# A change to a kernel

A Trainium2 kernel in Tile. Each change is traced through the code before it is run; then its result is given, and at the end why.

## The inputs

From the reference program:

~~~python
D_MODEL = 1024
BATCH = 1
SEQ = 512
DEPTH = 1
D_MIX = D_MODEL
HEAD_DIM = 64
SB_HEADS = 8
SB_WIDTH = SB_HEADS * HEAD_DIM
SG_HEADS = 8
SG_WIDTH = SG_HEADS * HEAD_DIM
D_IN = 3 * SB_WIDTH + 2 * SG_WIDTH
CHUNK = 128
Q_BLOCK = 128
N_GROUPS = 4
EXPERTS_PER_GROUP = 8
TOP_K = 2
D_EXPERT = 512
EPS = 1e-6
kernel_name = "hymba_style_stickbreak_sgmlp_hiermoe"
_drawn_inputs = setup_inputs
def setup_inputs(seed: int = 0) -> dict:
    key = jax.random.key(seed)
    ks = jax.random.split(key, 20)
    f32 = jnp.float32
    nrm = lambda k, shape, s: jax.random.normal(k, shape, f32) * s
    gain = lambda k, shape: 1.0 + 0.02 * jax.random.normal(k, shape, f32)
    L, G, E = DEPTH, N_GROUPS, EXPERTS_PER_GROUP
    return {
        "x": jax.random.normal(ks[0], (BATCH, SEQ, D_MODEL), f32),
        "attn_norm_g": gain(ks[1], (L, D_MODEL)),
        "w_in": nrm(ks[2], (L, D_MODEL, D_IN), D_MODEL ** -0.5),
        "sg_norm_g": gain(ks[3], (L, SG_WIDTH)),
        "w_spatial": nrm(ks[4], (L, SG_HEADS, CHUNK, CHUNK), CHUNK ** -0.5),
        "b_spatial": gain(ks[5], (L, SG_HEADS, CHUNK)),
        "sb_out_norm_g": gain(ks[6], (L, SB_WIDTH)),
        "sg_out_norm_g": gain(ks[7], (L, SG_WIDTH)),
        "w_out": nrm(ks[8], (L, D_MIX, D_MODEL), D_MIX ** -0.5),
        "ffn_norm_g": gain(ks[9], (L, D_MODEL)),
        "w_router_group": nrm(ks[10], (L, D_MODEL, G), D_MODEL ** -0.5),
        "b_router_group": nrm(ks[11], (L, G), 0.01),
        "w_router_expert": nrm(ks[12], (L, G, D_MODEL, E), D_MODEL ** -0.5),
        "b_router_expert": nrm(ks[13], (L, G, E), 0.01),
        "w_gate": nrm(ks[14], (L, G, E, D_MODEL, D_EXPERT), D_MODEL ** -0.5),
        "w_up": nrm(ks[15], (L, G, E, D_MODEL, D_EXPERT), D_MODEL ** -0.5),
        "w_down": nrm(ks[16], (L, G, E, D_EXPERT, D_MODEL), D_EXPERT ** -0.5),
        "final_norm_g": gain(ks[17], (D_MODEL,)),
    }
def setup_inputs(seed=0):
    import zlib
    import numpy as np
    out = dict(_drawn_inputs(seed))
    spreads = {}
    factors = {'sg_norm_g': 5.018,
     'b_spatial': 3.899,
     'sb_out_norm_g': 3.166,
     'sg_out_norm_g': 4.167,
     'ffn_norm_g': 3.012,
     'b_router_group': 4.4,
     'b_router_expert': 4.963,
     'final_norm_g': 2.876}
    for name, (base, spread) in spreads.items():
        noise = np.random.default_rng([zlib.crc32(name.encode()), seed]).standard_normal(out[name].shape)
        drawn = base * np.exp(spread * noise) if base else spread * noise
        out[name] = __import__('jax').numpy.asarray(drawn.astype(out[name].dtype))
    for name, factor in factors.items():
        out[name] = (out[name] * factor).astype(out[name].dtype)
    return out
~~~

## The kernel

This version passes the check below. Parts that the changes do not touch are left out, as marked.

~~~python
from contextlib import ExitStack
import concourse.bass as bass
import concourse.tile as tile
from concourse import mybir
from concourse.masks import make_identity
from concourse._compat import with_exitstack
F32 = mybir.dt.float32
F32R = mybir.dt.float32r
BF = mybir.dt.bfloat16
I32 = mybir.dt.int32
AF = mybir.ActivationFunctionType
OP = mybir.AluOpType
AX = mybir.AxisListType
ET = mybir.EngineType
PS = bass.MemoryType.PSUM
DR = bass.MemoryType.DRAM
P = 128
T = 512
NCH = 4
D = 1024
KD = 8
NH = 8
E = 32
F = 512
EPS = 1e-6
BIG = 1.0e30
SLOTS = 96
# ... lines 28 to 31 left out
PAD = 4096.0
NRB = 2
NP = 2
E0 = 0
GUU = (0, 1)
NRC = 0
NSB = 8
NYB = 3
CB = 1
EV = (0, 1)
SPL = (0, 0, 1, 1, 2, 3, 4, 5, 5, 6, 7, 8, 9, 9, 9, 9, 9, 9)
POOLP = ((0, 2), (0, 2), (0,))
@with_exitstack
def layer_kernel(ctx, tc, xr, xT, gT, w_inT, w_inR, sgg, wsT, bsp, sbg, sog, w_out, ffp, ffg, wr, br,
# ... lines 46 to 48 left out
    def bcast(ap2d, cols):
        return bass.AP(tensor=ap2d.tensor, offset=ap2d.offset, ap=[[0, P], [1, cols]])
    per = ctx.enter_context(tc.tile_pool(name="per", bufs=1))
    split = ctx.enter_context(tc.tile_pool(name="split", bufs=NSB))
    splits = [split] * NSB
    ringa = ctx.enter_context(tc.tile_pool(name="ringa", bufs=2))
    dram = ctx.enter_context(tc.tile_pool(name="dram", bufs=1, space=DR))
    h = per.tile([P, NCH, D], F32, name="h")
    xn_d = dram.tile([T, D], F32, name="xn_d")
    def raw_tile(name, pool=None):
        return (pool or ringa).tile([P, 4096], F32, tag="raw", name=name)
    def next_split():
        splits.append(splits.pop(0))
        return splits[-1]
    def more_splits(n, name, at):
        pool = ctx.enter_context(tc.tile_pool(name=name, bufs=n, side="right"))
        splits[at:at] = [pool] * n
    def split_piece(src, name, pool=False):
        hi, lo = (next_split().tile(list(src.shape), F32R, tag="hi", name=f"{i}_{name}") for i in ("hi", "lo"))
        nc.scalar.copy(hi, src)
        if pool:
            nc.gpsimd.tensor_tensor(lo, src, hi.bitcast(F32), op=OP.subtract)
        else:
            nc.vector.tensor_tensor(lo, src, hi.bitcast(F32), op=OP.subtract)
        return hi, lo
    def mm3(ps, l, r, first, last):
        (lh, ll), (rh, rl) = l, r
        nc.tensor.matmul(ps, lh, rh, start=first, stop=False)
        nc.tensor.matmul(ps, lh, rl, start=False, stop=False)
        nc.tensor.matmul(ps, ll, rh, start=False, stop=last)
    fea_s, feb_s, xtp = ExitStack(), ExitStack(), ExitStack()
    fea = fea_s.enter_context(tc.tile_pool(name="fea", bufs=1))
    fec = fea_s.enter_context(tc.tile_pool(name="fec", bufs=1))
    feb = feb_s.enter_context(tc.tile_pool(name="feb", bufs=1))
    xt = xtp.enter_context(tc.tile_pool(name="xtp", bufs=1, side="right")).tile([P, KD, T], F32, name="xt")
    gTs = per.tile([P, KD], F32, name="gTs")
    wqk = [raw_tile("wqk0").rearrange("p (b k c) -> p b k c", b=4, k=KD), None, None]
    wrow = [None, None]
    def load_wT(t_, i):
        dma(wqk[t_][:, i], w_inT[:, t_ * 4 + i])
# ... lines 89 to 96 left out
    def load_wR(i):
        wrow[i] = raw_tile(f"wr{i}").rearrange("p (k c) -> p k c", k=KD)
        for k in range(0, KD, 2):
            dma(wrow[i][:, k:k + 2], w_inR[:, i, k:k + 2])
# ... lines 101 to 104 left out
    identf = per.tile([P, P], F32, name="identf")
    make_identity(nc, identf)
    jp = feb.tile([P, P], I32, name="jp")
    nc.gpsimd.iota(jp, pattern=[[1, P]], base=0, channel_multiplier=-1)
    mhalf = per.tile([P, NCH], F32, name="mhalf")
    nc.gpsimd.memset(mhalf, -0.5)
    slotf = per.tile([P, P], F32, name="slotf")
    nc.gpsimd.iota(slotf, pattern=[[1, P]], base=0, channel_multiplier=0, allow_small_or_imprecise_dtypes=True)
    second = per.tile([P, 1], F32, name="second")
    sec = feb.tile([P, P], F32, name="sec")
    nc.gpsimd.iota(sec, pattern=[[1, SL2], [0, 2]], base=R0, channel_multiplier=0,
                   allow_small_or_imprecise_dtypes=True)
    nc.vector.scalar_tensor_tensor(sec, sec, 1.0, identf, op0=OP.mult, op1=OP.mult, accum_out=second)
    tlocf = per.tile([P, 1], F32, name="tlocf")
    nc.gpsimd.iota(tlocf, pattern=[[0, 1]], base=0, channel_multiplier=1, allow_small_or_imprecise_dtypes=True)
    nc.vector.tensor_tensor(second, second, tlocf, op=OP.subtract)
    codes = per.tile([P, NCH], F32, name="codes")
    nc.gpsimd.iota(codes, pattern=[[1, NCH]], base=-32, channel_multiplier=0, allow_small_or_imprecise_dtypes=True)
    tokc = per.tile([P, NCH], F32, name="tokc")
    nc.gpsimd.iota(tokc, pattern=[[P, NCH]], base=-int(PAD), channel_multiplier=1, allow_small_or_imprecise_dtypes=True)
    desc = per.tile([P, 32], F32, name="desc")
    nc.gpsimd.iota(desc, pattern=[[-1, 32]], base=32, channel_multiplier=0, allow_small_or_imprecise_dtypes=True)
    def rsqrt(dst, ms, n, add=EPS):
        nc.vector.tensor_scalar(ms, ms, add, None, op0=OP.add)
        nc.gpsimd.tensor_tensor(dst, ms, mhalf[:, :n], op=OP.pow)
    xhi = fea.tile([P, KD, T], F32R, tag="mh", name="xhi")
    xlo = fea.tile([P, KD, T], F32R, tag="ml", name="xlo")
    def split_T(t_, i):
        return split_piece(wqk[t_][:, i], f"w{t_}_{i}")
# ... lines 134 to 139 left out
    identb = feb.tile([P, P], BF, name="identb")
    nc.vector.tensor_copy(identb, identf)
    ucum = feb.tile([P, P], F32R, name="ucum")
    nc.vector.tensor_scalar(ucum, jp, 0.0, -1.0, op0=OP.is_le, op1=OP.mult)
    mones = feb.tile([P, P], F32R, name="mones")
    nc.vector.tensor_scalar(mones, jp, 0.0, -1.0, op0=OP.mult, op1=OP.add)
    cmask = feb.tile([P, P], BF, name="cmask")
    nc.vector.tensor_scalar(cmask, jp, 0.0, -BIG, op0=OP.is_le, op1=OP.mult)
    sggs = per.tile([P, NCH], F32, name="sggs")
    sbgs = per.tile([P, NCH], F32, name="sbgs")
    sogs = per.tile([P, NCH], F32, name="sogs")
    for t_, s_ in ((sggs, sgg), (sbgs, sbg), (sogs, sog)):
        dma(t_, s_)
    ms1 = per.tile([P, NCH], F32, name="ms1")
    rs1 = per.tile([P, NCH], F32, name="rs1")
    vgn = feb.tile([P, NCH, 512], F32, name="vgn")
    uT = feb.tile([P, NCH, T], F32, name="uT")
    sbT = feb.tile([P, NCH, T], F32, name="sbT")
    rsB = feb.tile([P, T], F32, name="rsB")
    xtp.close()
    att, attp, zps = ExitStack(), ExitStack(), ExitStack()
    ap_ = att.enter_context(tc.tile_pool(name="ap", bufs=1, side="right"))
    mp = attp.enter_context(tc.tile_pool(name="mp", bufs=2, space=PS))
    zp = zps.enter_context(tc.tile_pool(name="zp", bufs=2, space=PS))
    vr = ap_.tile([P, NCH, 512], F32, name="vr")
    def proj_T(t_, i, w=None, ps=None):
        w, wl = w or split_T(t_, i)
        if ps is None:
            ps = mp.tile([P, T], F32, tag="mm", name=f"pT{t_}_{i}")
        for k in range(KD):
            mm3(ps, (w[:, k], wl[:, k]), (xhi[:, k], xlo[:, k]), k == 0, k == KD - 1)
        return ps
    def proj_R(i, evac):
        pieces = [split_piece(wrow[i][:, 2 * j:2 * j + 2], f"w{i}_{j}") for j in range(4)]
        for c in range(NCH):
            ps = mp.tile([P, 512], F32, tag="mm", name=f"pR{i}_{c}")
            ts_ = slice(c * P, (c + 1) * P)
            for k in range(KD):
                hi, lo = pieces[k // 2]
                mm3(ps, (xhi[:, k, ts_], xlo[:, k, ts_]), (hi[:, k % 2], lo[:, k % 2]), k == 0, k == KD - 1)
            evac(c, ps)
    OFF = {0: 0, 1: 512, 3: 896, 2: 1024}
    ZW = 1280
    st, QK = {}, {}
    def evac_qk(hp, nm, ps, scale):
        t = ap_.tile([P, T], F32, tag=nm, name=f"{nm}{hp}")
        nc.vector.scalar_tensor_tensor(t, ps, scale, rsB, op0=OP.mult, op1=OP.mult)
        hi = ap_.tile([P, T], F32R, tag=nm + "h", name=f"{nm}h{hp}")
        lo = ap_.tile([P, T], F32R, tag=nm + "l", name=f"{nm}l{hp}")
        nc.scalar.copy(hi, t)
        nc.vector.tensor_tensor(lo, t, hi.bitcast(F32), op=OP.subtract)
        QK[hp, nm] = (hi, lo)
    def proj_qk(hp):
        i = 2 * (hp % 2)
        evac_qk(hp, "q", proj_T(hp // 2, i), 0.125)
        evac_qk(hp, "k", proj_T(hp // 2, i + 1), 1.0)
    def proj_qk0():
        zq = zp.tile([P, 3, T], F32, tag="z", name="zq")
        proj_T(0, 0, wq0, zq[:, 0])
        proj_T(0, 1, wk0, zq[:, 1])
        for c in range(NCH):
            if c % 2 == 0:
                nc.scalar.activation(vgn[:, 2:4].rearrange("p a b -> p (a b)"), h[:, c], AF.Square, scale=1.0 / 32.0, accum_out=ms1[:, c:c + 1])
            else:
                nc.vector.scalar_tensor_tensor(vgn[:, 0:2].rearrange("p a b -> p (a b)"), h[:, c], 1.0 / 1024.0,
                                               h[:, c], op0=OP.mult, op1=OP.mult, accum_out=ms1[:, c:c + 1])
# ... lines 206 to 211 left out
    def att_qk(hd):
        hp, r0 = hd // 2, (hd % 2) * 64
        z = zp.tile([P, 1536], F32, tag="z", name=f"z{hd}")
        (qh, ql), (kh, kl) = QK[hp, "q"], QK[hp, "k"]
        rs_ = slice(r0, r0 + 64)
        for c in range(NCH):
            zc = z[:, OFF[c]:OFF[c] + T - c * P]
            ks = slice(c * P, (c + 1) * P)
            for n, (kk, qq) in enumerate(((kh, qh), (kh, ql), (kl, qh))):
                nc.tensor.matmul(zc, kk[rs_, ks], qq[rs_, c * P:], start=n == 0 and c != 3, stop=False,
                                 skip_group_check=True)
            nc.tensor.matmul(z[:, OFF[c]:OFF[c] + P], identb, cmask, start=False, stop=True, skip_group_check=True)
        t = ap_.tile([P, ZW], F32, tag="t", bufs=2, name=f"t{hd}")
        hi = ap_.tile([P, ZW], F32R, tag="shi", bufs=2, name=f"shi{hd}")
        lo = ap_.tile([P, ZW], F32R, tag="slo", name=f"slo{hd}")
# ... lines 227 to 230 left out
        nc.vector.scalar_tensor_tensor(t, zz, 0.0, t, op0=OP.max, op1=OP.add)
        nc.vector.tensor_copy(hi, t)
        nc.vector.tensor_tensor(lo, t, hi.bitcast(F32), op=OP.subtract)
        st[hd] = (z, t, hi, lo)
    def att_cum(hd):
        z, t, hi, lo = st[hd]
        for c in range(NCH):
            o = OFF[c]
            for cc in range(c, NCH):
                oo, ww = OFF[cc], T - cc * P
                lhs = ucum if cc == c else mones
                dst = z[:, o + (cc - c) * P:o + (cc - c) * P + ww]
                nc.tensor.matmul(dst, lhs, hi[:, oo:oo + ww], start=False, stop=False, skip_group_check=True)
                nc.tensor.matmul(dst, lhs, lo[:, oo:oo + ww], start=False, stop=cc == NCH - 1,
                                 skip_group_check=True)
        nc.scalar.activation(t, z[:, :ZW], AF.Exp)
    def att_av(hp):
        for c in range(NCH):
            o, w = OFF[c], T - c * P
            for r in range(2):
                hd = 2 * hp + r
                z, t = st[hd][:2]
                nc.tensor.matmul(z[r * 64:r * 64 + 64, c * P:512], vr[:, c, hd * 64:(hd + 1) * 64], t[:, o:o + w],
                                 start=c == 0, stop=c == NCH - 1, skip_group_check=True)
        for r in range(2):
            nc.vector.tensor_copy(sbT[r * 64:r * 64 + 64, hp], st[2 * hp + r][0][r * 64:r * 64 + 64, :512])
    sqs, rsb = {}, {}
    def branch_sq(b, src, hp):
        if hp == 0:
            sqs[b] = feb.tile([P, T], F32, name=f"sq{b}")
            nc.scalar.activation(sqs[b], src[:, hp], AF.Square)
        else:
            t = feb.tile([P, T], F32, tag="sqt", bufs=2, name=f"sqt{b}_{hp}")
            nc.scalar.activation(t, src[:, hp], AF.Square)
            nc.gpsimd.tensor_tensor(sqs[b], sqs[b], t, op=OP.add)
    def branch_split(b, src, g, hp):
        nc.scalar.activation(mh[:, b * 4 + hp], src[:, hp], AF.Copy, scale=g[:, hp:hp + 1])
        nc.vector.scalar_tensor_tensor(ml[:, b * 4 + hp], src[:, hp], g[:, hp:hp + 1],
                                       mh[:, b * 4 + hp].bitcast(F32), op0=OP.mult, op1=OP.subtract)
    def branch_scale(b):
        pm = mp.tile([P, T], F32, tag="mm", name=f"pm{b}")
        for c in range(NCH):
            nc.tensor.matmul(pm[:, c:c + 1], sqs[b][:, c * P:(c + 1) * P], meanc, start=True, stop=True,
                             skip_group_check=True)
        msb = per.tile([P, NCH], F32, name=f"msb{b}")
        nc.vector.tensor_copy(msb, pm[:, :NCH])
        rsb[b] = per.tile([P, NCH], F32, name=f"rb{b}")
        rsqrt(rsb[b], msb, NCH)
    meanc = per.tile([P, 1], F32, name="meanc")
    nc.vector.memset(meanc, 1.0 / 512.0)
    wst = feb.tile([P, NH, P], F32, name="wst")
    bB = feb.tile([P, NCH, P], F32, name="bB")
# ... lines 283 to 298 left out
    ringb = ctx.enter_context(tc.tile_pool(name="ringb", bufs=NRB, side="right"))
    more_splits(4, "split2", len(splits))
    keep = ctx.enter_context(tc.tile_pool(name="keep", bufs=1, side="right"))
# ... lines 302 to 305 left out
    tril = feb.tile([P, P], F32, name="tril")
    nc.gpsimd.tensor_scalar(tril, jp, 0.0, None, op0=OP.is_ge)
    dma(wst, wsT)
    nc.gpsimd.tensor_tensor(wst, wst, tril[:, None, :].to_broadcast([P, NH, P]), op=OP.mult)
    for r in range(2):
        dma(bB[r * 64:(r + 1) * 64], bass.AP(tensor=bsp.tensor, offset=bsp.offset + r * P,
                                             ap=[[0, 64], [2 * P, NCH], [1, P]]))
    W = {}
    nraw = [0]
    def load_w(e, i):
        t_ = raw_tile(f"r{e}_{i}", rings[nraw[0] % len(rings)])
        nraw[0] += 1
        n = 4 if (e, i) == (E - 1, 2) else NP if e >= E0 else 1
        for j in range(n):
            js = slice(j * 4096 // n, (j + 1) * 4096 // n)
            dma(t_[:, js], (w_gate, w_up, w_down)[i][e][:, js])
        W.setdefault(e, [None] * 3)[i] = t_
# ... lines 323 to 325 left out
    def load_next(n=1):
        for x in order[nload[0]:nload[0] + n]:
            load_w(*x)
        nload[0] += n
    rings = [ringb] * NRB + [ringa] * 2
    load_next(NRB)
    wrs = fec.tile([P, KD, 36], F32, name="wrs")
    dma(wrs, wr)
    ffgs = fec.tile([P, KD], F32, name="ffgs")
    dma(ffgs, ffg)
    brB = fec.tile([P, 36], F32, name="brB")
    dma(brB, bcast(br, 36))
    msv = per.tile([P, NCH], F32, name="msv")
    rsv = per.tile([P, NCH], F32, name="rsv")
    def ev_vg(c, ps):
        nc.scalar.activation(vgn[:, c], ps, AF.Gelu_apprx_tanh, scale=rs1[:, c:c + 1])
        sq_ = feb.tile([P, T], F32, tag="sqt", bufs=2, name=f"sqv{c}")
        nc.scalar.activation(sq_, vgn[:, c], AF.Square, scale=512.0 ** -0.5, accum_out=msv[:, c:c + 1])
        rsqrt(rsv[:, c:c + 1], msv[:, c:c + 1], 1)
        nc.vector.tensor_scalar(vgn[:, c], vgn[:, c], rsv[:, c:c + 1], None, op0=OP.mult)
# ... lines 346 to 355 left out
    mh = fea.tile([P, KD, T], F32R, tag="mh", name="mhi")
    ml = fea.tile([P, KD, T], F32R, tag="ml", name="mlo")
    zps.close()
    wp = ExitStack()
    op_ = wp.enter_context(tc.tile_pool(name="op", bufs=3, space=PS))
    tp = wp.enter_context(tc.tile_pool(name="tp", bufs=1, space=PS))
    rp = wp.enter_context(tc.tile_pool(name="rp", bufs=1, space=PS))
    PW = {}
    def split_wo(b, n, i):
        src = wo[b][:, 2 * i:2 * i + 2, n * 512:(n + 1) * 512]
        PW.setdefault((b, n), []).append(split_piece(src, f"o{b}_{n}_{i}"))
    def wo_mm(ps, b, n, c, *ks):
        ts_ = slice(c * P, (c + 1) * P)
        for k in ks:
            hi, lo = PW[b, n][k // 2]
            mm3(ps, (mh[:, b * 4 + k, ts_], ml[:, b * 4 + k, ts_]), (hi[:, k % 2], lo[:, k % 2]), k == 0, k == 3)
    def wo_add(ps, b, n, c):
        cs = slice(n * 512, (n + 1) * 512)
        nc.vector.scalar_tensor_tensor(h[:, c, cs], ps, rsb[b][:, c:c + 1], h[:, c, cs], op0=OP.mult, op1=OP.add)
    def mix(hp):
        mx = mp.tile([P, T], F32, tag="mm", name=f"mx{hp}")
        for c in range(NCH):
            for r in range(2):
                hd = 2 * hp + r
                nc.tensor.matmul(mx[r * 64:(r + 1) * 64, c * P:(c + 1) * P], vgn[:, c, hd * 64:(hd + 1) * 64],
                                 wst[:, hd], start=True, stop=True, skip_group_check=True)
        tmp = feb.tile([P, T], F32, tag="sqt", bufs=2, name=f"tm{hp}")
        nc.vector.scalar_tensor_tensor(tmp.rearrange("p (c t) -> p c t", c=NCH), mx.rearrange("p (c t) -> p c t", c=NCH),
                                       sggs[:, hp:hp + 1], bB[:, hp, None, :].to_broadcast([P, NCH, P]),
                                       op0=OP.mult, op1=OP.add)
        nc.vector.tensor_tensor(uT[:, hp], uT[:, hp], tmp, op=OP.mult)
    XS, PC, GU, HS, YS, SG, SEL = {}, {}, {}, {}, {}, {}, {}
    def split_w(e, i, *pcs, pool=None):
        for pc in pcs:
            src = W[e][i][:, pc * 1024:(pc + 1) * 1024].rearrange("p (a c) -> p a c", a=2)
            PC[e, i, pc] = split_piece(src, f"e{e}_{i}_{pc}", pc in (POOLP[i] if pool is None else pool))
    early_splits = [(split_wo, 0, 1, 1), (split_wo, 1, 0, 0), (split_wo, 1, 0, 1), (split_wo, 1, 1, 0),
                    (split_wo, 1, 1, 1)]
    early_splits += [(split_w, 0, 0, pc) for pc in range(4)]
    def ahead(u):
        for f_ in early_splits[SPL[u]:SPL[u + 1]]:
            f_[0](*f_[1:])
            if f_ in ((split_wo, 0, 1, 1), (split_w, 0, 0, 0), (split_w, 0, 0, 3)):
                load_next()
    for n, i in ((0, 0), (0, 1), (1, 0)):
# ... lines 401 to 412 left out
    for u in range(8):
        n, c = divmod(u, 4)
        ps = op_.tile([P, 512], F32, tag="o", name=f"o0_{n}_{c}")
# ... lines 416 to 427 left out
    early = ctx.enter_context(tc.tile_pool(name="early", bufs=1, side="right"))
    xg = early.tile([SLOTS, D], F32, name="xg")
    nc.gpsimd.memset(xg, 0.0)
    rws = ExitStack()
    rw = rws.enter_context(tc.tile_pool(name="rw", bufs=1))
    ffB = rw.tile([P, KD, P], F32, name="ffB")
    dma(ffB, bcast(ffp, D))
    trib = rw.tile([P, P], BF, name="trib")
    nc.gpsimd.tensor_scalar(trib, slotf, tlocf, None, op0=OP.is_gt)
    onesb = rw.tile([P, P], BF, name="onesb")
    nc.gpsimd.memset(onesb, 1.0)
    def labels(t_, *runs):
        o = 0
        for v, w, m in runs:
            nc.gpsimd.iota(t_[:, o:o + w * m], pattern=[[1, w], [0, m]], base=v, channel_multiplier=0,
                           allow_small_or_imprecise_dtypes=True)
            o += w * m
    lab1 = rw.tile([P, SL1], F32, name="lab1")
    labels(lab1, (SL2, R0, 1), (SL0, SL2 - SL0, 1))
    perm = early.tile([P, 2, P], F32, name="perm")
    nc.gpsimd.memset(perm, -1.0)
    labels(perm[:, 0], (SL2, R0, 1), (SL0, SL2 - SL0, 1), (0, SL0, 1))
    labels(perm[:, 1], (SL0, SL2 - SL0, 2), (0, SL0, 2))
    nc.gpsimd.tensor_scalar(perm, perm, tlocf, None, op0=OP.is_equal)
    lg = rp.tile([P, NCH, 36], F32, name="lg")
    pos_ps = rp.tile([P, 160], F32, name="pos_ps")
    sps = mp.tile([P, 64], F32, tag="mm", name="sps")
    msh = rw.tile([P, 2, NCH], F32, name="msh")
    rs2 = per.tile([P, NCH], F32, name="rs2")
    L = rw.tile([P, NCH, 36], F32, name="L")
    G4 = L[:, :, :4]
    gm = rw.tile([P, NCH], F32, name="gm")
    m1 = rw.tile([P, NCH], F32, name="m1")
    m2 = rw.tile([P, NCH], F32, name="m2")
    oab = keep.tile([P, 2, NCH, 32], BF, name="oab")
    code = rw.tile([P, 2, NCH, 2, 32], BF, name="code")
    soh = rw.tile([P, 2, NCH, SL0], BF, name="soh")
    pos = keep.tile([P, 2, NCH], F32, name="pos")
    hT, xn = {}, {}
    def rt(name, *shape, dt=F32):
        return rw.tile([P, *shape], dt, name=name)
    def tred(o, i, op):
        nc.vector.tensor_reduce(o, i, axis=AX.X, op=op)
    def square(c, n):
        sq_ = rw.tile([P, 512], BF, tag="sq", bufs=1, name=f"rsq{c}_{n}")
        nc.scalar.activation(sq_, h[:, c, n * 512:(n + 1) * 512], AF.Square,
                             scale=1.0 / 32.0, accum_out=msh[:, n, c:c + 1])
        if n == 0:
            nc.vector.tensor_scalar(msh[:, 0, c:c + 1], msh[:, 0, c:c + 1], EPS, None, op0=OP.add)
        else:
            rsqrt(rs2[:, c:c + 1], msh[:, 1, c:c + 1], 1, msh[:, 0, c:c + 1])
    def with_gain(c, n, eng):
        if n == 0:
            xn[c] = rw.tile([P, KD, P], F32, tag="xn", bufs=2, name=f"xn{c}")
        ps_ = slice(n * 64, (n + 1) * 64)
        eng.tensor_tensor(xn[c][:, :, ps_], h[:, c, n * 512:(n + 1) * 512].rearrange("t (p k) -> t k p", k=KD),
                          ffB[:, :, ps_], op=OP.mult)
    def store_xn(c):
        nc.scalar.activation(xn[c], xn[c], AF.Copy, scale=rs2[:, c:c + 1])
        dma(xn_d[c * P:(c + 1) * P], xn[c])
    def turn(c, n):
        pt = tp.tile([P, 512], F32, tag="pt", name=f"pt{c}_{n}")
        for k in range(4):
            kk = n * 4 + k
            nc.tensor.transpose(pt[:, k * P:(k + 1) * P], h[:, c, kk * P:(kk + 1) * P], identf)
        hT[c, n] = rw.tile([P, 4, P], F32, tag="hT", bufs=2, name=f"hT{c}_{n}")
        nc.scalar.copy(hT[c, n], pt.rearrange("p (k t) -> p k t", k=4))
    def logits(c, n):
        for k in range(4):
            nc.tensor.matmul(lg[:, c], hT[c, n][:, k], wrs[:, n * 4 + k], start=n == 0 and k == 0,
                             stop=n == 1 and k == 3, skip_group_check=True)
    def first_max(name, val, mx, n):
        sc = rw.tile([P, n], F32, tag=f"sc{n}", bufs=2, name=name + "_s")
        m = rw.tile([P, 1], F32, tag="fm", bufs=4, name=name + "_m")
        nc.vector.scalar_tensor_tensor(sc, val, mx, desc[:, :n], op0=OP.is_equal, op1=OP.mult)
        yield
        tred(m, sc, OP.max)
        yield
        return sc, m
    def route(c):
# ... lines 508 to 513 left out
        pen = rw.tile([P, 4], F32, tag="pen", bufs=2, name=f"pen{c}")
        nc.vector.tensor_scalar(pen, sc, m, -BIG, op0=OP.not_equal, op1=OP.mult)
        yield
        em = rw.tile([P, 32], F32, tag="em", bufs=2, name=f"em{c}")
# ... lines 518 to 520 left out
        yield
        for w, mx in enumerate((m1, m2)):
            tred(mx[:, c1], em, OP.max)
            yield
            sc, m = yield from first_max(f"o{w}{c}", em, mx[:, c1], 32)
            nc.vector.tensor_scalar(oab[:, w, c], sc, m, None, op0=OP.is_equal)
            yield
            if w == 0:
                nc.vector.scalar_tensor_tensor(em, oab[:, 0, c], -3.0 * BIG, em, op0=OP.mult, op1=OP.add)
                yield
        if c == NCH - 1:
            nc.scalar.activation(code[:, :, c, 0], oab[:, :, c], AF.Copy, scale=tlocf)
        else:
            nc.gpsimd.tensor_scalar(code[:, :, c, 0], oab[:, :, c], tlocf, None, op0=OP.mult)
        nc.gpsimd.tensor_scalar(code[:, :, c, 1], oab[:, :, c], float(c - 32), None, op0=OP.mult)
    def go(n, *gens):
        for _ in range(n):
            for g in gens:
                next(g, None)
    def pos_mm(c):
        ms = [(trib if cc == c else onesb, oab[:, w, cc]) for cc in range(c + 1) for w in range(2)]
        for i, (l_, r_) in enumerate(ms):
            nc.tensor.matmul(pos_ps[:, c * 32:(c + 1) * 32], l_, r_, start=i == 0, stop=i == len(ms) - 1,
                             skip_group_check=True)
    def positions(c):
        for w in range(2):
            jk = rw.tile([P, 32], F32, tag="jk", bufs=2, name=f"jk{c}_{w}")
            nc.vector.scalar_tensor_tensor(jk, pos_ps[:, c * 32:(c + 1) * 32], 1.0, oab[:, w, c], op0=OP.mult,
                                           op1=OP.mult, accum_out=pos[:, w, c:c + 1])
        nc.vector.tensor_tensor(soh[:, :, c], slotf[:, None, :SL0].to_broadcast([P, 2, SL0]),
                                pos[:, :, c:c + 1].to_broadcast([P, 2, SL0]), op=OP.is_equal)
    def onehot(oh, lab, n, sh):
        nc.vector.tensor_tensor(oh[:, :, :n], lab[:, None, :n].to_broadcast([P, 8, n]),
                                sh.rearrange("p w c -> p (w c)")[:, :, None].to_broadcast([P, 8, n]), op=OP.is_equal)
    def shifted(base, pool, name):
        sh = pool.tile([P, 2, NCH], F32, tag="ssh", bufs=1, name=f"ssh{name}")
        nc.vector.tensor_scalar(sh, pos, float(-base), None, op0=OP.add)
        return sh
    def rows_mm(ps, oh, cs, n):
        for c in cs:
            for w in range(2):
                nc.tensor.matmul(ps[:n], oh[:, w, c], code[:, w, c].rearrange("p a e -> p (a e)"),
                                 start=w == 0 and c == 0, stop=w == 1 and c == NCH - 1, skip_group_check=True)
    def rows(ps, name, n):
        tl = rw.tile([P, 32], F32, tag="stl", bufs=1, name=f"stl{name}")
        nc.vector.tensor_scalar(tl[:n], ps[:n, :32], PAD, None, op0=OP.add)
        gi = keep.tile([P, 32], I32, name=f"gi{name}")
        nc.vector.scalar_tensor_tensor(gi[:n], ps[:n, 32:], 128.0, tl[:n], op0=OP.mult, op1=OP.add)
        return gi
    R = [route(c) for c in range(NCH)]
    for u in range(9):
        c, n = divmod(u, 2)
        pc, pn = divmod(u - 1, 2)
        if u < 8:
            ps = op_.tile([P, 512], F32, tag="o", name=f"o1_{n}_{c}")
            wo_mm(ps, 1, n, c, 0, 1)
        if 3 <= u < 8:
            go(12 if u == 7 else 8, R[(u - 3) // 2])
        if u > 0:
            if u == 8:
                go(8, R[2])
            square(pc, pn)
            turn(pc, pn)
            with_gain(pc, pn, nc.vector if u == 8 else nc.gpsimd)
            if u == 8:
                pos_mm(2)
# ... lines 587 to 613 left out
    GI = [rows(sps, "a", SL0)]
    def gather(e, part):
        n, o = ((SL0, SL1), (SL1, 0))[part]
        gi = GI[part]
        nc.gpsimd.indirect_dma_start(out=xg[o:o + n], out_offset=None, in_=xn_d,
                                     in_offset=bass.IndirectOffsetOnAxis(ap=gi[:n, e:e + 1], axis=0),
                                     bounds_check=T - 1, oob_is_err=False)
    counts = {}
    def count(e, en):
        if (e, en) not in counts:
            counts[e, en] = nc.values_load(cnt[:1, e:e + 1], engines=[en], min_val=0, max_val=T)
        return counts[e, en]
    def over(e):
        with tc.If(count(e, ET.Pool) > SL0):
            gather(e, 1)
    gather(0, 0)
    split_w(0, 1, 0, 1)
    cnt = keep.tile([P, 33], I32, name="cnt")
    nc.vector.tensor_copy(cnt[:, :32], pos_ps[:, 128:160])
    gb = tp.tile([P, 64], F32, tag="pt", name="spsb")
# ... lines 634 to 640 left out
    gd = keep.tile([P, NCH, 4], F32, name="gd")
    nc.vector.tensor_tensor(gd, G4, gm[:, :, None].to_broadcast([P, NCH, 4]), op=OP.subtract)
    dd = keep.tile([P, NCH], F32, name="dd")
    nc.vector.tensor_tensor(dd, m2, m1, op=OP.subtract)
    cw = keep.tile([P, 2, NCH], F32, name="cw")
    two = keep.tile([P, 32], F32, name="two")
    nc.vector.tensor_scalar(two, pos_ps[:, 128:160], float(SL2), None, op0=OP.is_le)
    rsel = keep.tile([P, 32], F32, name="rsel")
# ... lines 649 to 653 left out
    mo = ctx.enter_context(tc.tile_pool(name="mo", bufs=1))
    tokf = mo.tile([P, T], mybir.dt.int16, name="tokf")
    nc.gpsimd.iota(tokf, pattern=[[1, T]], base=0, channel_multiplier=0)
    cf = mo.tile([P, 8, 2, 32], F32, tag="oh", bufs=2, name="cf")
    def weights():
        ge = mo.tile([P, NCH, 4], F32, name="ge")
        nc.scalar.activation(ge, gd, AF.Exp)
        gs, rr, den = (mo.tile([P, NCH], F32, name=n) for n in ("gs", "rr", "den"))
# ... lines 662 to 666 left out
        for w in range(2):
            for i, v in enumerate((tokc, cw[:, w])):
                nc.vector.tensor_tensor(cf[:, w * NCH:(w + 1) * NCH, i], oab[:, w],
                                        v[:, :, None].to_broadcast([P, NCH, 32]), op=OP.mult)
    def slot_tables(ps, oh):
        for i in range(8):
            nc.tensor.matmul(ps, oh[:, i], cf[:, i].rearrange("p a e -> p (a e)"), start=i == 0, stop=i == 7)
    psg = ctx.enter_context(tc.tile_pool(name="psg", bufs=2, space=PS))
    psm = ctx.enter_context(tc.tile_pool(name="psm", bufs=6, space=PS))
    def bank(name, *shape):
        return psm.tile([P, *shape], F32, tag="m", name=name)
    def parts(xs, x):
        nc.scalar.copy(xs[:, :, :SLOTS, 0], x)
        nc.vector.tensor_tensor(xs[:, :, :SLOTS, 1], x, xs[:, :, :SLOTS, 0].bitcast(F32), op=OP.subtract)
    xs2 = [mo.tile([P, KD, P, 2], F32R, name=f"xs_{i}") for i in range(2)]
    hs1 = mo.tile([P, 4, P, 2], F32R, name="hs")
    for t_ in (*xs2, hs1):
        nc.vector.tensor_scalar(t_[:, :, SLOTS:].rearrange("p k s a -> p k (s a)"),
                                identf[:, None, :2 * R0].to_broadcast([P, t_.shape[1], 2 * R0]), 0.0, None,
                                op0=OP.mult)
    def prep(e):
        xs = xs2[e % 2]
        for n in range(2):
            px = bank(f"px{e}_{n}", 4, SLOTS)
            for k in range(4):
                kk = 4 * n + k
                nc.tensor.transpose(px[:, k], xg[:, kk * P:(kk + 1) * P], identf[:SLOTS, :SLOTS])
            ks = slice(4 * n, 4 * n + 4)
            parts(xs[:, ks], px)
        XS[e] = xs
        SEL[e] = mo.tile([P, SLOTS], F32, tag="sel", bufs=2, name=f"sel{e}")
        nc.vector.tensor_scalar(SEL[e], slotf[:, :SLOTS], rsel[:, e:e + 1], None, op0=OP.is_equal)
    def product(e, blocks, first, last):
        mm = nc.tensor.matmul
        with tc.If(count(e, ET.PE) > SL2) as cmp:
            for (x, hi, lo, ps), f_, l_ in zip(blocks, first, last):
                mm(ps, x[:, :, 0], hi, start=f_, stop=False, skip_group_check=True)
                mm(ps, x[:, :, 0], lo, start=False, stop=False, skip_group_check=True)
                mm(ps, x[:, :, 1], hi, start=False, stop=l_, skip_group_check=True)
        with cmp.Else():
            for (x, hi, lo, ps), f_, l_ in zip(blocks, first, last):
                xa = x[:, R0:SLOTS].rearrange("p s a -> p (s a)")
                mm(ps, xa, hi, start=f_, stop=False, skip_group_check=True)
                mm(ps, xa, lo, start=False, stop=l_, skip_group_check=True)
    def gate_up(e, i):
        ps = GU[e, i] = psg.tile([P, F], F32, tag="gu", name=f"gu{e}_{i}")
        product(e, [(XS[e][:, k], PC[e, i, k // 2][0][:, k % 2], PC[e, i, k // 2][1][:, k % 2], ps)
                    for k in range(KD)], [k == 0 for k in range(KD)], [k == KD - 1 for k in range(KD)])
    def evac(e, i, eng=None):
        SG[e, i] = mo.tile([P, 4, P], F32, tag="sg", name=f"sg{e}_{i}")
        (nc.scalar.copy, nc.vector.tensor_copy)[EV[i] if eng is None else eng](SG[e, i], GU[e, i].rearrange("s (p j) -> s j p", j=4))
    def turned(e, i):
        ft = bank(f"ft{e}_{i}", 4, SLOTS)
        for j in range(4):
            nc.tensor.matmul(ft[:, j], SG[e, i][:, j], SEL[e], start=True, stop=True, skip_group_check=True)
        return ft
    def act_gate(e):
        g = mo.tile([P, 4, SLOTS], F32, tag="g", name=f"g{e}")
        nc.scalar.activation(g, turned(e, 0), AF.Silu)
        SG[e] = g
    def act_up(e, hs=None):
        t_ = SG[e]
        nc.vector.tensor_tensor(t_, turned(e, 1), SG[e], op=OP.mult)
        HS[e] = hs1 if hs is None else hs
        parts(HS[e], t_)
    def down(e):
        YS[e] = [bank(f"y{e}_{n}", 512) for n in range(2)]
        b = [(j, n) for j in range(4) for n in range(2)]
        product(e, [(HS[e][:, j], PC[e, 2, j][0][:, n], PC[e, 2, j][1][:, n], YS[e][n]) for j, n in b],
                [j == 0 for j, _ in b], [j == 3 for j, _ in b])
    def results(e, ph=None, pl=None, tag=None):
        if tag is None:
            yh = mo.tile([P, D], F32R, tag="yh", bufs=NYB, name=f"yh{e}")
            yl = mo.tile([P, D], F32R, tag="yl", bufs=NYB, name=f"yl{e}")
        else:
            yh, yl = ph.tile([P, D], F32R, tag=tag, name=f"yh{e}"), pl.tile([P, D], F32R, tag=tag, name=f"yl{e}")
        for n in range(2):
            cs = slice(n * 512, (n + 1) * 512)
            nc.scalar.activation(yh[:, cs], YS[e][n], AF.Copy, scale=tab[:, 1, e:e + 1])
            nc.vector.scalar_tensor_tensor(yl[:, cs], YS[e][n], tab[:, 1, e:e + 1], yh[:, cs].bitcast(F32),
                                           op0=OP.mult, op1=OP.subtract)
        YS[e] = (yh, yl)
    OHT = {}
    def target(e, pool=None, tag=None):
        if tag is None:
            OHT[e] = mo.tile([P, T], F32R, tag="oh", bufs=2, name=f"oh{e}")
        else:
            OHT[e] = pool.tile([P, T], F32R, tag=tag, name=f"oh{e}")
        (nc.gpsimd if tag else nc.vector).tensor_scalar(OHT[e], tokf, tab[:, 0, e:e + 1], None, op0=OP.is_equal)
    def add_rows(ps, e, u, first, last):
        (yh, yl), oh = YS[e], OHT[e]
        c, n = divmod(u, 2)
        for i, y in enumerate((yh, yl)):
            nc.tensor.matmul(ps, oh[:, c * P:(c + 1) * P], y[:, n * 512:(n + 1) * 512], start=first and i == 0,
                             stop=last and i == 1)
    def into_h(ps, u):
        c, n = divmod(u, 2)
        cs = slice(n * 512, (n + 1) * 512)
        nc.vector.tensor_tensor(h[:, c, cs], ps, h[:, c, cs], op=OP.add)
    def combine(es, *units):
        for u in units:
            ps = bank(f"cb{es[0]}_{u}", 512)
            for e in es:
                add_rows(ps, e, u, e == es[0], e == es[-1])
            into_h(ps, u)
    tab = keep.tile([P, 2, 32], F32, name="tab")
    def tables():
        tabd = mo.tile([P, 2, 32], F32, name="tabd")
        ohf = mo.tile([P, 8, SLOTS], F32, tag="yh", bufs=NYB, name="ohf")
        onehot(ohf, slotf, SLOTS, pos)
        ps = bank("pst", 64)
        slot_tables(ps[:SLOTS], ohf)
        nc.vector.tensor_copy(tabd[:SLOTS].rearrange("p a e -> p (a e)"), ps[:SLOTS])
        pst = [bank(f"pst{i}", 2, 32) for i in range(2)]
        for i in range(2):
            nc.tensor.matmul(pst[i].rearrange("p a e -> p (a e)"), perm[:SLOTS, i],
                             tabd[:SLOTS].rearrange("p a e -> p (a e)"), start=True, stop=True)
        nc.vector.tensor_copy(tab, pst[0])
        nc.vector.tensor_tensor(tabd, pst[1], tab, op=OP.subtract)
        nc.vector.tensor_tensor(tabd, tabd, two[:, None, :].to_broadcast([P, 2, 32]), op=OP.mult)
        nc.vector.tensor_tensor(tab, tab, tabd, op=OP.add)
        nc.vector.tensor_scalar(tab[:, 0], tab[:, 0], PAD, None, op0=OP.add)
    EN = [ET.PE, ET.Activation, ET.DVE, ET.Pool, ET.SP]
    def big(e, nm, gi, tf):
        def tl(name, *shape):
            return mo.tile([P, *shape], F32, tag="yh", bufs=NYB, name=name + nm)
        def weights_of(i):
            for j in range(4):
                w = mo.tile([P, 1024], F32, tag="yl", bufs=NYB, name=f"w2{nm}_{i}_{j}")
                dma(w, (w_gate, w_up, w_down)[i][e][:, j * 1024:(j + 1) * 1024])
                yield j, w
        xg2 = tl("xg2", D)
        nc.gpsimd.memset(xg2, 0.0)
        nc.gpsimd.indirect_dma_start(out=xg2, out_offset=None, in_=xn_d,
                                     in_offset=bass.IndirectOffsetOnAxis(ap=gi[:, e:e + 1], axis=0),
                                     bounds_check=T - 1, oob_is_err=False)
        x2 = tl("x2", KD, P)
        for n in range(2):
            px = bank(f"p2{nm}_{n}", 4, P)
            for k in range(4):
                kk = 4 * n + k
                nc.tensor.transpose(px[:, k], xg2[:, kk * P:(kk + 1) * P], identf)
            nc.vector.tensor_copy(x2[:, 4 * n:4 * n + 4], px)
        pg = []
        for i in range(2):
            ps = bank(f"g2{nm}_{i}", F)
            for j, w in weights_of(i):
                for a in range(2):
                    nc.tensor.matmul(ps, x2[:, 2 * j + a], w[:, a * 512:(a + 1) * 512], start=j == 0 and a == 0,
                                     stop=j == 3 and a == 1)
            pg.append(ps)
        g2 = tl("gg", 4, P)
        nc.scalar.activation(g2, pg[0].rearrange("s (p j) -> s j p", j=4), AF.Silu)
        nc.vector.tensor_tensor(g2, pg[1].rearrange("s (p j) -> s j p", j=4), g2, op=OP.mult)
        ft = bank(f"f2{nm}", 4, P)
        for j in range(4):
            nc.tensor.transpose(ft[:, j], g2[:, j], identf)
        h2 = tl("h2", 4, P)
        nc.vector.tensor_copy(h2, ft)
        y2 = tl("y2", D)
        py = [bank(f"yy{nm}_{n}", 512) for n in range(2)]
        for j, w in weights_of(2):
            for n in range(2):
                nc.tensor.matmul(py[n], h2[:, j], w[:, n * 512:(n + 1) * 512], start=j == 0, stop=j == 3)
        for n in range(2):
            nc.scalar.activation(y2[:, n * 512:(n + 1) * 512], py[n], AF.Copy, scale=tf[:, 1, e:e + 1])
        oh = tl("o2", T)
        nc.vector.tensor_scalar(oh, tokf, tf[:, 0, e:e + 1], None, op0=OP.is_equal)
        for c in range(NCH):
            for n in range(2):
                cs = slice(n * 512, (n + 1) * 512)
                ps = bank(f"c2{nm}_{c}_{n}", 512)
                nc.tensor.matmul(ps, oh[:, c * P:(c + 1) * P], y2[:, cs], start=True, stop=True)
                nc.vector.tensor_tensor(h[:, c, cs], ps, h[:, c, cs], op=OP.add)
    def beyond():
        n_max = nc.values_load(cnt[:1, 32:33], engines=EN, min_val=0, max_val=T)
        with tc.If(n_max > SLOTS):
            for j in range(4):
                with tc.If(n_max > SLOTS + j * P):
                    oh2 = mo.tile([P, 8, P], F32, tag="yh", bufs=NYB, name=f"oh2{j}")
                    onehot(oh2, slotf, P, shifted(SLOTS + P * j, mo, f"x{j}"))
                    ps = bank(f"pt2{j}", 2, 32)
                    slot_tables(ps.rearrange("p a e -> p (a e)"), oh2)
                    tf = mo.tile([P, 2, 32], F32, tag="tf", name=f"tf{j}")
                    gi = mo.tile([P, 32], I32, tag="gi2", name=f"gi2{j}")
                    nc.vector.tensor_copy(tf, ps)
                    nc.vector.tensor_scalar(tf[:, 0], tf[:, 0], PAD, None, op0=OP.add)
                    nc.vector.tensor_copy(gi, tf[:, 0])
                    for e in range(E):
                        n_e = nc.values_load(cnt[:1, e:e + 1], engines=EN, min_val=0, max_val=T)
                        with tc.If(n_e > SLOTS + j * P):
                            big(e, f"{e}_{j}", gi, tf)
    split_w(0, 1, 2, 3, pool=(2,))
    load_next()
    prep(0)
    weights()
    gather(1, 0)
    over(1)
    for e in range(E - 1):
        due = ((e - 3, e - 2), range(4)) if e % 2 else ((e - 4, e - 3), range(4, 8))
        es, units = due if e > 2 else ((), ())
        if e > 0:
            evac(e - 1, 1)
        if e > 1:
            split_w(e, 0, 2, 3)
            load_next()
        gate_up(e, 0)
        if e == 0:
            split_w(1, 0, 0, 1, pool=(1,))
        if e == 1:
            tables()
            beyond()
        if e > 0:
            split_w(e - 1, 2, 0, 1)
        evac(e, 0)
        if e == 0:
            split_w(1, 0, 2, 3, pool=())
            load_next()
            gate_up(e, 1)
        else:
            act_up(e - 1)
            split_w(e - 1, 2, 2, 3)
            load_next()
        prep(e + 1)
        if e + 2 < E:
            gather(e + 2, 0)
            over(e + 2)
        act_gate(e)
        if e > 0:
            combine(es, *units[:CB])
            down(e - 1)
            split_w(e, 1, 0, 1)
            combine(es, *units[CB:])
            if e % 2 == 0:
                target(e - 2)
                target(e - 1)
            split_w(e, 1, 2, 3)
            load_next()
            results(e - 1)
            gate_up(e, 1)
            split_w(e + 1, 0, 0, 1)
    a, b = E - 2, E - 1
    es = (a - 2, a - 1)
    last = {}
    def adds(u, *es_):
        new = u not in last
        if new:
            last[u] = psg.tile([P, F], F32, tag="gu", name=f"cl{u}") if u in GUU else bank(f"cl{u}", 512)
        for e in es_:
            add_rows(last[u], e, u, new and e == es_[0], e == b)
    split_w(b, 0, 2, 3, pool=(2,))
    load_next()
    evac(a, 1, 0)
    gate_up(b, 0)
    split_w(b, 1, 0, 1, pool=(0,))
    evac(b, 0, 1)
    split_w(b, 1, 2, 3, pool=(2,))
    load_next()
    act_up(a)
    combine(es, 0)
    act_gate(b)
    target(a, next_split(), "hi")
    target(b, next_split(), "hi")
    combine(es, 1, 2)
    split_w(a, 2, 0, 1, pool=(0,))
    gate_up(b, 1)
    evac(b, 1, 0)
    split_w(a, 2, 2, 3, pool=(2,))
    combine(es, 3)
    split_w(b, 2, 0, 1, pool=(1,))
    act_up(b, xs2[E % 2][:, :4])
    down(a)
    split_w(b, 2, 2, 3, pool=())
    finB = next_split().tile([P, D], F32, tag="hi", name="finB")
    dma(finB, bcast(fing, D))
    combine(es, 4, 5)
    results(a)
    down(b)
    for u in (0, 1):
        adds(u, a)
    results(b, next_split(), next_split(), "hi")
    for u in (6, 7):
        adds(u, *es)
    ms3 = per.tile([P, NCH, 2], F32, name="ms3")
    rs3 = per.tile([P, NCH], F32, name="rs3")
    sq3 = next_split().tile([P, 512], F32, tag="hi", name="sq3")
    o = [next_split().tile([P, D], F32, tag="hi", name=f"o{c}") for c in range(NCH)]
    def squares(c, n):
        cs = slice(n * 512, (n + 1) * 512)
        nc.scalar.activation(sq3, h[:, c, cs], AF.Square, scale=1.0 / 32.0, accum_out=ms3[:, c, n:n + 1])
    def mean(c):
        nc.vector.tensor_scalar(ms3[:, c, :1], ms3[:, c, :1], ms3[:, c, 1:], EPS, op0=OP.add, op1=OP.add)
        nc.gpsimd.tensor_tensor(rs3[:, c:c + 1], ms3[:, c, :1], mhalf[:, :1], op=OP.pow)
    def scaled(c):
        if c == 0:
            nc.scalar.activation(o[c], o[c], AF.Copy, scale=rs3[:, c:c + 1])
            dma(out[c * P:(c + 1) * P], o[c])
            return
        for n in range(2):
            cs = slice(n * 512, (n + 1) * 512)
            nc.vector.scalar_tensor_tensor(o[c][:, cs], h[:, c, cs], rs3[:, c:c + 1], finB[:, cs], op0=OP.mult,
                                           op1=OP.mult)
            if n == 1 or c == NCH - 1:
                cs = cs if c == NCH - 1 else slice(0, D)
                dma(out[c * P:(c + 1) * P, cs], o[c][:, cs])
    for c in range(NCH):
        for n in range(2):
            u = 2 * c + n
            adds(u, *((a, b) if c > 0 else (b,)))
            into_h(last[u], u)
            squares(c, n)
        if c == 0:
            nc.gpsimd.tensor_tensor(o[0], h[:, 0], finB, op=OP.mult)
        else:
            mean(c - 1)
        if c == 1:
            scaled(0)
    scaled(1)
    mean(3)
    scaled(2)
    scaled(3)
    manual.close()
def lay_out(x, attn_norm_g, w_in, sg_norm_g, w_spatial, b_spatial, sb_out_norm_g, sg_out_norm_g, w_out,
            ffn_norm_g, w_router_group, b_router_group, w_router_expert, b_router_expert,
            w_gate, w_up, w_down, final_norm_g):
    import numpy as np
    c = np.ascontiguousarray
    def cols(v, n):
        return c(v.reshape(n, P).T)
    xs = x.reshape(T, D)
    wr = np.concatenate([w_router_group[0]] + [w_router_expert[0, g] for g in range(4)], axis=1)
    br = np.concatenate([b_router_group[0], b_router_expert[0].reshape(-1)])
    return {
        "xr": c(xs),
        "xT": c(xs.T.reshape(KD, P, T).transpose(1, 0, 2)),
        "gT": cols(attn_norm_g[0], KD),
        "w_inT": c(w_in[0].reshape(KD, P, 20, P).transpose(1, 2, 0, 3)[:, [0, 4, 1, 5, 2, 6, 3, 7, 12, 13, 14, 15]]),
        "w_inR": c(w_in[0].reshape(KD, P, 5, 512).transpose(1, 2, 0, 3)[:, [2, 4]]),
        "sgg": cols(sg_norm_g[0], NCH),
        "wsT": c(w_spatial[0].transpose(2, 0, 1)),
        "bsp": c(b_spatial[0]),
        "sbg": cols(sb_out_norm_g[0], NCH),
        "sog": cols(sg_out_norm_g[0], NCH),
        "w_out": c(w_out[0].reshape(2, NCH, P, D).transpose(0, 2, 1, 3)),
        "ffp": c(ffn_norm_g[0].reshape(P, KD).T.reshape(1, D)),
        "ffg": cols(ffn_norm_g[0], KD),
        "wr": c(wr.reshape(KD, P, 36).transpose(1, 0, 2)),
        "br": c(br.reshape(1, 36)),
        "w_gate": c(w_gate.reshape(E, P, KD * F)),
        "w_up": c(w_up.reshape(E, P, KD * F)),
        "w_down": c(w_down.reshape(E, P, 4 * D)),
        "fing": c(final_norm_g.reshape(1, D)),
    }
_OUT = (1, 512, 1024)
def kernel(**inputs):
    import numpy as np
    import concourse.bacc as bacc
    from concourse.bass_utils import run_bass_kernel_spmd
    nc = bacc.Bacc("TRN2", target_bir_lowering=False, num_devices=1)
    arrays = lay_out(**{k: np.asarray(v) for k, v in inputs.items()})
    aps = {k: nc.dram_tensor(k, a.shape, mybir.dt.from_np(a.dtype), kind="ExternalInput").ap()
           for k, a in arrays.items()}
    res = nc.dram_tensor("res", (T, D), F32, kind="ExternalOutput").ap()
# ... lines 1030 to 1034 left out
~~~

## The check

Each version is built for the chip and then run in the instruction-level simulator with its race detector on. The run must end, and the outputs must be finite and agree with the reference within bounds. A version can fail by a data race, a semaphore race, a deadlock, NaN or inf, wrong values, a read of memory that it has not written, or a refusal by the build. The simulator fills memory that was never written with NaN and refuses most reads of bytes that still belong to an earlier tile. Tile gives a tile its slot at its first write; tiles of one tag take their slots in the order in which the code first writes them, while other ready work may be reordered; a deadlock over slots is found when the kernel is built.

## Change 1, to the kernel above

~~~diff
--- before.py
+++ after.py
@@ -747,12 +747,9 @@
                                            op0=OP.mult, op1=OP.subtract)
         YS[e] = (yh, yl)
     OHT = {}
-    def target(e, pool=None, tag=None):
-        if tag is None:
-            OHT[e] = mo.tile([P, T], F32R, tag="oh", bufs=2, name=f"oh{e}")
-        else:
-            OHT[e] = pool.tile([P, T], F32R, tag=tag, name=f"oh{e}")
-        (nc.gpsimd if tag else nc.vector).tensor_scalar(OHT[e], tokf, tab[:, 0, e:e + 1], None, op0=OP.is_equal)
+    def target(e, at=None):
+        OHT[e] = mo.tile([P, T], F32R, tag="oh", bufs=2, name=f"oh{e}") if at is None else at
+        (nc.vector if at is None else nc.gpsimd).tensor_scalar(OHT[e], tokf, tab[:, 0, e:e + 1], None, op0=OP.is_equal)
     def add_rows(ps, e, u, first, last):
         (yh, yl), oh = YS[e], OHT[e]
         c, n = divmod(u, 2)
@@ -925,22 +922,24 @@
     act_up(a)
     combine(es, 0)
     act_gate(b)
-    target(a, next_split(), "hi")
-    target(b, next_split(), "hi")
+    for i, e in enumerate((a, b)):
+        target(e, xs2[E % 2][:, 4 + 2 * i:6 + 2 * i].rearrange("p k s a -> p (k s a)"))
     combine(es, 1, 2)
     split_w(a, 2, 0, 1, pool=(0,))
     gate_up(b, 1)
     evac(b, 1, 0)
-    split_w(a, 2, 2, 3, pool=(2,))
     combine(es, 3)
+    split_w(a, 2, 2, pool=())
+    act_up(b, xs2[E % 2][:, :4])
+    split_w(a, 2, 3, pool=())
     split_w(b, 2, 0, 1, pool=(1,))
-    act_up(b, xs2[E % 2][:, :4])
     down(a)
-    split_w(b, 2, 2, 3, pool=())
     finB = next_split().tile([P, D], F32, tag="hi", name="finB")
     dma(finB, bcast(fing, D))
-    combine(es, 4, 5)
+    combine(es, 4)
     results(a)
+    split_w(b, 2, 2, 3, pool=(3,))
+    combine(es, 5)
     down(b)
     for u in (0, 1):
         adds(u, a)
~~~

### Trace

1. The hunks in order.
 - `target`: the parameters `pool, tag` become `at`. The default path still takes `mo` tag "oh"; the other path writes a given view, on `nc.gpsimd`.
 - Tail, targets: two `next_split()` tiles of tag "hi" go. The one-hot rows of a=30 and b=31 land in `xs2[E % 2][:, 4 + 2 * i:6 + 2 * i]`, that is `xs2[0]`, k 4:6 and 6:8.
 - Tail, split of (30,2): pieces 2 and 3 are split after `combine(es, 3)`, singly, with the low parts on the vector engine; `act_up(b, ...)` moves between them.
 - Tail, end: `finB` now comes before the split of (31,2) pieces 2 and 3, piece 3 goes to Pool, and `results(a)` moves ahead of `combine(es, 5)`.

2. Shape and type of the new view. `xs2` is `mo.tile([P, KD, P, 2], F32R, ...)`, so one k is 256 elements and two are 512 = T. The strides are 256, 2, 1, so "p k s a -> p (k s a)" merges into one run. `add_rows` slices `oh[:, c * P:(c + 1) * P]` for c=0..3, columns 0:128 to 384:512, all inside. The dtype is F32R, as the old tile had. The instruction reads `tokf` and `tab` and writes SBUF on GpSimd; nothing lies in PSUM, which the Trainium skill's PSUM page forbids to that engine.

3. Is `xs2[0]` still wanted as expert input when the targets write it? `prep(e)` fills `xs2[e % 2]`: expert 30 in `xs2[0]`, expert 31 in `xs2[1]`. Readers of expert 30 are `gate_up(30, 0)` and `gate_up(30, 1)`, both in trip e=30; the second is near the end of that trip, ahead of the tail. The tail calls only `gate_up(b, ...)`, which reads `xs2[1]`. No later `prep` exists, since trip 30 makes `prep(31)`. The write is a WAR against matmuls inside an If block, on the same tile, and Tile's access history orders it. Closed by `xs = xs2[e % 2]`.

4. Do the two one-hots meet HS[31]? `act_up(b, xs2[E % 2][:, :4])` writes k 0..3; the targets take 4:6 and 6:8. `down(b)` reads `HS[e][:, j]` for j=0..3 only. In the branch that reads `x[:, :, 0]`, slots 96..127 are read too: they were zeroed at the start for every k, `parts` writes only `:SLOTS`, and the targets never touch k 0..3. Disjoint bytes, and the padding stays zero. If the tracker treats the tile coarsely, its edges run target, act_up, down, adds, which is program order and makes no cycle.

5. Who writes OHT before it is read? OHT[30] is first read by `adds(u, a)` after `down(b)`, OHT[31] in the last loop; both targets precede. Trips e=2,4,..,30 call `target(e - 2)` and `target(e - 1)` with `at=None`, so 28 and 29 still sit in the two "oh" slots, read by `combine(es, ...)` and `adds(u, *es)`. No third "oh" tile is requested after them. No stale name is left.

6. Slots of the split ring: can the new order hold more than exists? The printed pools give `NSB = 8` plus 4 = 12 positions at least; more may be added in omitted lines. Each piece takes two.
 - At (30,2) pieces 0,1: the oldest live are (31,1) pieces 0..3, 8 tiles, until `gate_up(b, 1)`; plus 4 makes a window of 12. Previously the two targets made 14.
 - Then `gate_up(b, 1)` ends the 8. (30,2) pieces 2 and 3 bring the live set to 8, (31,2) pieces 0,1 to 12. The window from (30,2) piece 0 is again exactly 12.
 - `down(a)` ends 8. `finB`: 4 + 1 = 5. (31,2) pieces 2,3: 9.
 - `down(b)` ends the (31,2) tiles. From `finB`: 1 + 4 pieces + 2 of `results(b)` + 1 `sq3` + 4 `o` = 12 positions, with `finB` live to the end.
 Every reused position, even with 12, belonged to a tile whose last reader stands earlier in the code. All tiles are 4 KiB or smaller.

7. Is any weight piece used before its split? `down(a)` reads `PC[e, 2, j]` for j=0..3: 0,1 early, 2 and 3 split one by one before it. `down(b)` reads (31,2) 0,1 from before `down(a)`, and 2,3 from after `results(a)`. `split_w(a, 2, 2, pool=())` passes one value into `*pcs`, and `pool=(3,)` selects `nc.gpsimd.tensor_tensor` on SBUF operands. The `load_next()` calls are untouched; the last stands before all these splits, so W[30][2] and W[31][2] get the same loads. The exact list `order` is partly left out, but its consumption count does not change.

8. Does moving `act_up(b, ...)` upset the single "sg" and "g" slots? `evac(b, 1, 0)` takes "sg" after `turned(b, 0)` in `act_gate(b)` has read the former tile; `act_up(b)` reads it afterwards. `SG[b]` is g31, allocated after `act_up(a)` wrote hs1 from g30. hs1 for expert 30 is read by `down(a)`, and `act_up(b)` writes `xs2[0]`, not hs1. In the tail, one earlier place does write ahead of its reader: `evac(b, 0, 1)` stands before `act_up(a)`. Its wait is for `turned(a, 1)`, which needs SG[30,1], SEL and a bank; neither these nor `gate_up(b, 0)`, ahead of it on the tensor engine, wait for `evac(b, 0, 1)` or for work behind it on the vector engine, so there is no cycle.

9. PSUM tags. Tag "m" has 6 banks. The sequence is now ft31_1, y30_0, y30_1, cb4, cb5, y31_0, y31_1, cl6, cl7. `results(a)` frees y30 before cb5 is written in code order; at most 4 are live. In the final loop cl6 and cl7 with cl2..cl5 make 6. cl0 and cl1 use the two "gu" slots, free after `evac(b, 0, 1)` and `evac(b, 1, 0)`. The limits hold.

10. Tags "yh" and "yl", `NYB = 3`: at `results(a)` experts 28 and 29 are held for `combine(es, 5)` and `adds(6/7)`, and 30 takes the third. Expert 27 ended with units 4..7 in trip 30, since `due` there is (26, 27). `results(b)` uses split tiles. It fits exactly.

11. Sum over units. Experts 28, 29: units 0; 1,2; 3; 4; 5 by `combine`, 6 and 7 by `adds`. Experts 30, 31: units 0,1 start with a, the others get both in the final loop, and `stop` falls on b. Each counted once. The new loop variables `i, e` rebind names no later closure reads freely: `adds` binds its own `e`, and a and b are unchanged.

12. Weighing. No fault followed from any step. The riskiest new access is GpSimd's write of `xs2[0][:, 4:8]`; it is closed by `gate_up(e, 1)` in trip 30 being the last reader there and by HS[31] being confined to `[:, :4]`. The tightest count is the split ring's window of 12 against at least 12. The forecast is that the version passes.

Verdict before the run: it passes the check (chance of passing: 90 in 100).

### Result

The version passed the check.

## Why change 1 passed

A near version deadlocked:

~~~text
DeadlockException: Deadlock detected!
Tile lo_e31_2_3_26876 (needed by I-26878, InstTensorTensor from kernel.py::70) is waiting for a slot of tag 'hi' of pool 'split3' (bufs=4); all of that tag's slots are held by hi_e31_2_3_26875, lo_e31_2_2_26872, oh30_26716, oh31_26718.
If the tiles on a line above must be live at the same time, raise bufs= for their tag or give some of them another tag.
  line 1032, in kernel: with tile.TileContext(nc) as tc:
~~~

From that version to this one:

~~~diff
--- before.py
+++ after.py
@@ -748,10 +748,7 @@
         YS[e] = (yh, yl)
     OHT = {}
-    def target(e, pool=None, tag=None):
-        if tag is None:
-            OHT[e] = mo.tile([P, T], F32R, tag="oh", bufs=2, name=f"oh{e}")
-        else:
-            OHT[e] = pool.tile([P, T], F32R, tag=tag, name=f"oh{e}")
-        (nc.gpsimd if tag else nc.vector).tensor_scalar(OHT[e], tokf, tab[:, 0, e:e + 1], None, op0=OP.is_equal)
+    def target(e, at=None):
+        OHT[e] = mo.tile([P, T], F32R, tag="oh", bufs=2, name=f"oh{e}") if at is None else at
+        (nc.vector if at is None else nc.gpsimd).tensor_scalar(OHT[e], tokf, tab[:, 0, e:e + 1], None, op0=OP.is_equal)
     def add_rows(ps, e, u, first, last):
         (yh, yl), oh = YS[e], OHT[e]
@@ -926,6 +923,6 @@
     combine(es, 0)
     act_gate(b)
-    target(a, next_split(), "hi")
-    target(b, next_split(), "hi")
+    for i, e in enumerate((a, b)):
+        target(e, xs2[E % 2][:, 4 + 2 * i:6 + 2 * i].rearrange("p k s a -> p (k s a)"))
     combine(es, 1, 2)
     split_w(a, 2, 0, 1, pool=(0,))
~~~

The split ring is where it could most easily have broken. The near version's `target(a, next_split(), "hi")` and its twin put the one-hots of 30 and 31 in the ring, and their first readers, `adds(u, a)` and later, stand after `down(b)`.

Counting ring tiles from oh30 in the near version: 2 one-hots, 8 for (30,2), 4 for (31,2) pieces 0 and 1, `finB`, then 4, so lo of piece 3 is number 19. The message shows it waiting in 'split3' (bufs=4), held by both one-hots, lo of piece 2 and hi of piece 3. `down(b)` needs all four tiles of pieces 2 and 3, and the one-hots are freed only after it: a cycle. A ring of 16 fits this (likely; part of the list is not printed).

The passing version writes the one-hots into `xs2[E % 2][:, 4 + 2 * i:6 + 2 * i]`, which expert 30 no longer needs after `gate_up(30, 1)`; `HS[31]` stays in `[:, :4]`. The ring tiles reused for (31,2) then belong to work ending at `gate_up(b, 1)` or `down(a)`, both ahead of `down(b)`.

The kernel before change 1 had the one-hots in the ring too, but split (31,2) pieces 2 and 3 before `finB`, so that lo was number 18 and, on 16, fits.

The rule, a slot held until its last reader, comes from the message and code.

On a chip. No chip run of this version is shown, and a pass in the simulator leaves that open.

The trace in hindsight. Step 6 decided it: it removed the two one-hots from the ring and recounted the windows as 12, which holds even on the printed minimum of 8 + 4. Steps 3 and 4 closed the price of the move, the overwrite of `xs2[0]`. Step 6 mentioned left-out lines ("more may be added in omitted lines"); the message shows such a pool, split3. Step 7 rested on the partly left-out `order`. The result settles for the simulator the write after `gate_up(30, 1)` and the sg order of step 8. The trace did not say why one-hots in the ring would be dangerous: their readers come after `down(b)`.

To carry over. When a change reorders tiles in a rotating ring of slots, count from each long-lived tile to the tile that reuses its pool, and check that no tile needed before that long-lived tile's last reader has to wait for its slot.
